# A change to a kernel

A Trainium2 kernel in raw Bass. Each change is traced through the code before it is run; then its result is given, and at the end why.

## The inputs

From the reference program:

~~~python
D_MODEL = 1024
BATCH = 1
SEQ = 256
DEPTH = 1
DEC_BATCH = 8
DEC_SEQ = 8
PAST_LEN = 2048
PAGE_SIZE = 128
N_META = 16
D_MIX = D_MODEL
C_A = D_MIX // 2
HEAD_A = 64
H_A = C_A // HEAD_A
C_B = D_MIX - C_A
CONV_W = 31
D_DECAY_LORA = 64
D_AAA_LORA = 64
D_GATE_LORA = 128
SHIFT_COLS = 3 * C_A + D_DECAY_LORA + D_AAA_LORA + D_GATE_LORA
IN_COLS = SHIFT_COLS + 2 * C_B
N_EXPERTS = 32
TOP_K = 4
D_FF = D_MODEL
SWIGLU_LIMIT = 7.0
SWIGLU_ALPHA = 1.702
MOE_BLOCK = 128
RMS_EPS = 1e-5
LN_EPS = 1e-5
GN_EPS = 64e-5
kernel_name = "rwkv7_conformer_conv_moe_hybrid_step"
~~~

The reference program's inputs, by name, type and shape:

~~~text
x_prompt: float32 [1, 256, 1024]
x_sample: float32 [8, 8, 1024]
state_wkv: float32 [1, 8, 8, 64, 64]
state_shift: float32 [1, 8, 1792]
state_conv: float32 [1, 8, 30, 512]
meta_tokens: float32 [16, 1024]
norm_mix: float32 [1, 1024]
w_in: float32 [1, 1024, 2816]
tshift_mu: float32 [1, 1792]
decay_w0: float32 [1, 512]
decay_w2: float32 [1, 64, 512]
iclr_a0: float32 [1, 512]
iclr_a2: float32 [1, 64, 512]
gate_g2: float32 [1, 128, 512]
k_k: float32 [1, 512]
k_a: float32 [1, 512]
r_k: float32 [1, 8, 64]
lnx_w: float32 [1, 512]
lnx_b: float32 [1, 512]
glu_b: float32 [1, 1024]
dw_weight: float32 [1, 31, 512]
dw_bias: float32 [1, 512]
conv_ln_w: float32 [1, 512]
conv_ln_b: float32 [1, 512]
w_out: float32 [1, 1024, 1024]
norm_ffn: float32 [1, 1024]
w_router: float32 [1, 1024, 32]
b_router: float32 [1, 32]
w_gate: float32 [1, 32, 1024, 1024]
b_gate: float32 [1, 32, 1024]
w_up: float32 [1, 32, 1024, 1024]
b_up: float32 [1, 32, 1024]
w_down: float32 [1, 32, 1024, 1024]
b_down: float32 [1, 32, 1024]
norm_final: float32 [1024]
~~~

## The kernel

This version passes the check below. Parts that the changes do not touch are left out, as marked.

~~~python
from contextlib import ExitStack
import concourse.bass as bass
from concourse import mybir
ALU = mybir.AluOpType
ACT = mybir.ActivationFunctionType
AX = mybir.AxisListType
F32 = mybir.dt.float32
BF16 = mybir.dt.bfloat16
I32 = mybir.dt.int32
U32 = mybir.dt.uint32
P = 128
DM = 1024
KC = DM // P
META, SEQ = 16, 256
NPR = META + SEQ
NSEQ, SL = 8, 8
NSA = NSEQ * SL
NT = NPR + NSA
TILES = [(0, 128), (128, 128), (256, NT - 256)]
CA, CB = 512, 512
NH, HD = 8, 64
NPAIR = NH // 2
# ... lines 23 to 26 left out
NE, TOPK = 32, 4
LIMIT, ALPHA = 7.0, 1.702
RMS_EPS, LN_EPS, GN_EPS = 1e-5, 1e-5, 64e-5
HALF_DECAY = 0.6065306597126334
UNIT = 2048
RING = 8
# ... lines 33 to 43 stand in the diff
LEVELS = [6, 6, 6, 6, 4, 3]
EXTP = HIST + NPR
EXTS = HIST + SL
def build(nc, a):
    ctx = ExitStack()
    with ctx:
        stage_sems = []
        def sem(name):
            return ctx.enter_context(nc.semaphore(name))
        def lsem(name):
            stage_sems.append(nc.alloc_semaphore(name))
            return stage_sems[-1]
# ... lines 56 to 59 left out
        bank = ctx.enter_context(nc.psum_tensor("bank", [P, 8, 512], F32))
        ring = ctx.enter_context(nc.sbuf_tensor("ring", [P, RING, UNIT], F32))
        arena_words = 36800
        arena = ctx.enter_context(nc.sbuf_tensor("arena", [P, arena_words], F32))
        cursor = [0]
        def shaped(v, *shape):
            if len(shape) == 2:
                return v.rearrange("p (a b) -> p a b", b=shape[1])
            if len(shape) == 3:
                return v.rearrange("p (a b c) -> p a b c", b=shape[1], c=shape[2])
            return v
        def take(*shape, dt=F32):
            n = 1
            for d in shape:
                n *= d
            words = (n + 1) // 2 if dt == BF16 else n
            v = arena[:, cursor[0]:cursor[0] + words]
            cursor[0] += words
            assert cursor[0] <= arena_words, (cursor[0], arena_words)
            if dt != F32:
                v = v.bitcast(dt)
            return shaped(v, *shape)
        def b3(ap, n):
            return ap.unsqueeze(2).broadcast_to([ap.shape[0], ap.shape[1], n])
        def b2(ap, n):
            return ap.unsqueeze(1).broadcast_to([ap.shape[0], n, ap.shape[1]])
        ident = take(P)
# ... lines 87 to 104 left out
        gffn = take(KC)
        small = take(64)
# ... lines 107 to 109 left out
        blocktab = take(NBLK + 2, dt=I32)
        Zc = take(NPAIR, HD)
        ZBD = take(NPAIR, P)
        mixer_start = cursor[0]
        rT, kT, vT, ldT, kkT, bT, gT, bonT, yT, zT = [take(4, NT) for _ in range(10)]
        zsBD = take(NSEQ * NPAIR, P)
        mixer_end = cursor[0]
# ... lines 117 to 119 left out
        unit_landed = [sem(f"unit_landed{i}") for i in range(RING)]
        unit_used = sem("unit_used")
        out_stored = sem("out_stored")
        stores = [0]
        def slot(t, n):
            return ring[:, t % RING, :].rearrange("p (c n) -> p c n", n=n)
        def load_unit(sp, t):
            if t >= RING:
                sp.wait_ge(unit_used, t - RING + 1)
            if t < UNITS_IN:
                n = IN_ORDER[t]
                src = a["w_in"][0].rearrange("(c p) n -> p c n", p=P)[:, :, n * 256:(n + 1) * 256]
                sp.dma_start(slot(t, 256), src).then_inc(unit_landed[t % RING], 16)
            else:
                u = OUT_ORDER[t - UNITS_IN]
                src = a["w_out"][0].rearrange("(c p) n -> p c n", p=P)[:, 2 * u:2 * u + 2, :]
                sp.dma_start(slot(t, DM), src).then_inc(unit_landed[t % RING], 16)
        def wait_unit(eng, t):
            eng.wait_ge(unit_landed[t % RING], 16 * (t // RING + 1))
# ... lines 139 to 142 left out
        def chain(eng, s):
            n = [0]
            def link(ins):
                n[0] += 1
                ins.then_inc(s, 1)
                eng.wait_ge(s, n[0])
            return link
        cursor[0] = mixer_end
# ... lines 151 to 197 left out
        ms_ready = lsem("ms_ready")
        rms_ready = lsem("rms_ready")
        xn_ready = lsem("xn_ready")
        x_turned = lsem("x_turned")
# ... lines 202 to 233 left out
        def wait_proj(eng, n):
            if n % 2:
                eng.wait_ge(unit_used, n // 2 + 1)
            else:
                eng.wait_ge(proj_first, n // 2 + 1)
        with nc.Block() as block:
            @block.sync
            def _(sp):
# ... lines 242 to 261 left out
                sp.dma_start(a["conv_sample"][0][:, 0:HIST - SL, :],
                             a["state_conv"][0][:, SL:HIST, :]).then_inc(out_stored, 16)
# ... lines 264 to 266 left out
                sp.dma_start(a["shift_prompt"][0, 0].rearrange("(b p) -> b p", p=P),
                             lastT[0:NBA, :]).then_inc(out_stored, 16)
                sp.dma_start(a["shift_sample"][0].rearrange("s (b p) -> (s b) p", p=P),
                             lastT[NBA:NBA * (1 + NSEQ), :]).then_inc(out_stored, 16)
                sp.wait_ge(cout_copied, 2)
                sp.dma_start(a["conv_prompt"][0, 0], cpT[0:HIST, :]).then_inc(out_stored, 16)
                for s in range(NSEQ):
                    sp.dma_start(a["conv_sample"][0, s, HIST - SL:HIST, :],
                                 csT[SL * s:SL * s + SL, :]).then_inc(out_stored, 16)
                sp.wait_ge(out_stored, 16 * (4 + NSEQ))
# ... lines 277 to 312 left out
            def _(act):
                at = 0
# ... lines 315 to 476 left out
            def _(dve):
# ... lines 478 to 508 left out
                for i, (t0, n) in enumerate(TILES):
                    link(V.tensor_tensor_reduce(out=junk[0:n, :], in0=xt[0:n, i, :], in1=xt[0:n, i, :], scale=1.0,
                                                scalar=0.0, op0=ALU.mult, op1=ALU.add,
                                                accum_out=small[0:n, 8 + i:9 + i]))
# ... lines 513 to 554 left out
                for i, cb in enumerate(a_order):
                    b = i % 2
                    dst = [rT, kT, vT][cb // 4][:, cb % 4, :] if cb < 12 else lor_in[:, cb - 12, :]
# ... lines 558 to 593 left out
        cursor[0] = mixer_end
# ... lines 595 to 622 left out
        flat = arena[:, mixer_start:mixer_start + 6 * 4 * NT]
# ... lines 624 to 642 left out
        S = {n: lsem("scan_" + n) for n in names}
# ... lines 644 to 653 left out
        def scan_block(g):
# ... lines 655 to 657 left out
            with nc.Block() as block:
# ... lines 659 to 707 left out
                def _(act):
                    A = nc.scalar
# ... lines 710 to 775 left out
                def _(pe):
# ... lines 777 to 872 left out
                    def finish_y(q, c):
                        pe.wait_ge(S["unbd_ready"], c + 1)
                        y_part(q, bufs[q]["UnBD"], bufs[q]["M2T"], start=False, stop=True).then_inc(S["y_done"], 1)
# ... lines 876 to 887 left out
                    for q, c in prompt:
# ... lines 889 to 903 left out
                        pe.wait_ge(S["x_ready"], whole[c])
# ... lines 905 to 908 left out
                        mm.then_inc(S["u_done"], 1)
# ... lines 910 to 918 left out
                    if pair[1] == 5:
# ... lines 920 to 929 left out
                        pe.wait_ge(S["x_ready"], whole[c])
# ... lines 931 to 942 left out
                        mm.then_inc(S["u_done"], 1)
# ... lines 944 to 948 left out
                        mm.then_inc(S["y_done"], 1)
# ... lines 950 to 961 left out
                def _(dve):
# ... lines 963 to 1004 left out
                        V.tensor_tensor(b["A"], b2(identc, NPAIR), b["tmp"], ALU.subtract)\
# ... lines 1006 to 1027 left out
                    for q, c in enumerate(pair):
# ... lines 1029 to 1033 left out
                        if c == 5:
# ... lines 1035 to 1037 left out
                            V.tensor_tensor(zT, zT, b2(zvar, 4), ALU.mult).then_inc(S["z_normed"], 1)
# ... lines 1039 to 1058 left out
                        else:
# ... lines 1060 to 1063 left out
                            for j in range(NPAIR):
                                V.tensor_tensor(shaped(Ux[:, j, :], NSEQ, HD), b2(b["Un"][:, j, :], NSEQ),
                                                b3(seqrow, HD), ALU.mult).then_inc(S["ux_ready"], 1)
                            dve.wait_ge(S["z_sig"], 1)
                            V.tensor_tensor(zT, zT, zsq, ALU.mult).then_inc(S["zT_ready"], 1)
                            dve.wait_ge(S["y_done"], 6)
# ... lines 1070 to 1072 left out
                            for j, bi in enumerate((0, 3, 2, 1)):
                                dve.wait_ge(S["zs_done"], j + 1)
                                zn = shaped(zso[:, j, :], NSEQ, HD)
                                for i in range(2):
                                    last = V.tensor_tensor(
                                        half(zn, i), half(shaped(bk(q, bi), NSEQ, HD), i),
                                        zs[64 * i:64 * i + 64, :, j, 64 * i:64 * i + 64], ALU.add)
                                last.then_inc(S["state_sum"], 1)
                                dve.wait_ge(S["state_sum"], 6 + j)
                                V.tensor_tensor(zn, zn, b3(b["eL"][:, j, SL - 1:C:SL], HD), ALU.mult)\
                                    .then_inc(S["zso_ready"], 1)
# ... lines 1084 to 1176 stand in the diff
            def _(sp):
                sp.dma_start(acc[0:META, 0, :], a["meta_tokens"]).then_inc(F["acc_in"], 16)
                sp.dma_start(acc[META:P, 0, :], a["x_prompt"][0, 0:P - META, :]).then_inc(F["acc_in"], 16)
                sp.dma_start(acc[:, 1, :], a["x_prompt"][0, P - META:2 * P - META, :]).then_inc(F["acc_in"], 16)
                sp.dma_start(acc[0:META, 2, :], a["x_prompt"][0, 2 * P - META:SEQ, :]).then_inc(F["acc_in"], 16)
                sp.dma_start(acc[META:META + NSA, 2, :],
                             a["x_sample"].rearrange("s t d -> (s t) d")).then_inc(F["acc_in"], 16)
                sp.dma_start(wr, a["w_router"][0].rearrange("(c p) e -> p c e", c=KC)).then_inc(F["wr_in"], 16)
                sp.dma_start(brow, a["b_router"].broadcast_to([P, NE])).then_inc(F["wr_in"], 16)
                sp.dma_start(gffn2, a["norm_ffn"][0].rearrange("(c p) -> p c", c=KC),
                             allow_slow_non_contiguous=True).then_inc(F["wr_in"], 16)
                sp.dma_start(gffn, a["norm_ffn"][0].rearrange("(p c) -> p c", c=KC)).then_inc(F["gffn_in"], 16)
                for i, nm in enumerate(("b_gate", "b_up", "b_down")):
# ... lines 1190 to 1207 stand in the diff
                        sp.dma_start(a["y_prompt"][0, 0:P - META, :], acc[META:P, 0, :]).then_inc(out_stored, 16)
                    elif i == 1:
                        sp.dma_start(a["y_prompt"][0, P - META:2 * P - META, :], acc[:, 1, :])\
                            .then_inc(out_stored, 16)
                    else:
                        sp.dma_start(a["y_prompt"][0, 2 * P - META:SEQ, :], acc[0:META, 2, :])\
                            .then_inc(out_stored, 16)
                        sp.dma_start(a["y_sample"].rearrange("s t d -> (s t) d"), acc[META:META + NSA, 2, :])\
                            .then_inc(out_stored, 16)
                sp.wait_ge(out_stored, 16 * (stores[0] + 9 + 4))
            @block.gpsimd
            def _(pool):
                T = nc.gpsimd
                T.memset(lgT[0:NE, :], 0.0).then_inc(F["lgt_zeroed"], 1)
# ... lines 1222 to 1228 left out
                pstep(T.tensor_copy(bias3[2 * NE:3 * NE], brows[0:NE]))
                nc.gpsimd.sem_inc(F["bias_ready"], 1)
            @block.scalar
            def _(act):
                A = nc.scalar
# ... lines 1234 to 1285 stand in the diff
                        .then_inc(F["fin_root"], 1)
            @block.tensor
            def _(pe):
# ... lines 1289 to 1296 left out
                for u in range(UNITS_OUT):
# ... lines 1298 to 1302 left out
                    def add_chunk(i, c):
                        t0, n = TILES[i]
                        cc = 2 * OUT_ORDER[u] + c
# ... lines 1306 to 1311 left out
                    if u < UNITS_OUT - 1:
# ... lines 1313 to 1318 left out
                        mm.then_inc(unit_used, 1)
                    else:
                        for i in range(3):
                            add_chunk(i, 0)
                            add_chunk(i, 1).then_inc(F["wout_tile"] if i < 2 else unit_used, 1)
                pe.wait_ge(F["yvar_ready"], 4)
                for i, (t0, n) in enumerate(TILES):
                    pe.wait_ge(F["acc_ready"], 2 * i + 2)
                    for hb in range(2):
                        for c in range(4):
                            mm = M.transpose(bank[:, H2_BANKS[i] + hb, c * P:c * P + n],
# ... lines 1330 to 1340 stand in the diff
                for i in range(3):
                    mm = M.transpose(bank[:, 7, NE * i:NE * i + NE], lgT[0:NE, i * P:i * P + P], ident[0:NE, 0:NE])
                mm.then_inc(F["logits_done"], 1)
                def turn_states(groups):
                    for n in groups:
                        if n >= 2:
                            pe.wait_ge(F["st_copied"], n - 1)
                        for q in range(4):
                            src = zso[:, n // 2, C * (4 * (n % 2) + q):C * (4 * (n % 2) + q) + C] if n < 8 \
# ... lines 1350 to 1356 stand in the diff
                    for k in range(i):
                        M.matmul(o, onesbf, maskbf[:, k, :], start=(k == 0), stop=False)
                    M.matmul(o, tribf[0:n, :], maskbf[0:n, i, :], start=(i == 0), stop=True)
                for i, (t0, n) in enumerate(TILES):
# ... lines 1361 to 1434 stand in the diff
                link = chain(dve, F["dstep"])
                for j in range(4):
# ... lines 1437 to 1440 left out
                V.tensor_tensor(ysq, yT, yT, ALU.mult).then_inc(F["y_squared"], 1)
# ... lines 1442 to 1454 left out
                link(V.tensor_tensor(yT, yT, bonT, ALU.add))
                V.tensor_tensor(yT, yT, gT, ALU.mult).then_inc(F["yT_ready"], 1)
# ... lines 1457 to 1462 stand in the diff
                        dve.wait_ge(F["wout_tile"], i + 1)
                    else:
                        dve.wait_ge(unit_used, UPRE)
                    for hb in range(2):
                        o = acc[0:n, i, 512 * hb:512 * hb + 512]
                        V.tensor_tensor(o, o, bank[0:n, 2 * i + hb, :], ALU.add).then_inc(F["acc_ready"], 1)
# ... lines 1469 to 1483 stand in the diff
                                                  small[:, 28 + i:29 + i], brow, ALU.mult, ALU.add)
                link(last)
# ... lines 1486 to 1498 left out
                def over_k(dst, src):
                    v = src.rearrange("p (i k) e -> p i k e", k=TOPK)
                    link(V.tensor_tensor(dst, v[:, :, 0, :], v[:, :, 1, :], ALU.add))
                    for k in range(2, TOPK):
# ... lines 1503 to 1508 stand in the diff
                link(V.tensor_scalar(rankm, rankm, -1.0, None, ALU.add))
                link(V.tensor_copy(cnt, bank[:, 3, NE * 3:NE * 4]))
                V.memset(blockbase[:, 0:NE], 0.0)
                link(V.tensor_copy(blocktab[:, 0:NE], exp_iota))
                def expert_of(n):
                    return dve.value_load(blocktab[0:1, bass.ds(n, 1)], min_val=0, max_val=NE - 1)
                def make_p(n, e, stepped):
                    stepped(V.tensor_scalar(rk, rankm[:, :, bass.ds(e, 1)], blockbase[:, bass.ds(n, 1)], None,
                                            ALU.subtract))
                    for i, (t0, m) in enumerate(TILES):
                        last = V.tensor_scalar(Pm[0:m, i, :], slot_iota[0:m, :], rk[0:m, i:i + 1], None,
                                               ALU.is_equal)
                    last.then_inc(F["p_ready"], 1)
                def make_pg(e):
                    for i, (t0, m) in enumerate(TILES):
# ... lines 1524 to 1542 stand in the diff
                    link(V.tensor_tensor(esum, esum, eg[:, :, k], ALU.add))
                link(V.reciprocal(erec, esum))
                link(V.tensor_tensor(eg, eg, b3(erec, TOPK), ALU.mult))
                for i in range(3):
                    h = hot[:, TOPK * i:TOPK * i + TOPK, :]
                    last = V.tensor_tensor(h, h, b3(eg[:, i, :], NE), ALU.mult)
# ... lines 1549 to 1556 stand in the diff
                link(V.tensor_copy(incA, extra))
                src, dst = incA, incB
                for d in (1, 2, 4, 8, 16):
                    V.tensor_copy(dst[:, 0:d], src[:, 0:d])
                    link(V.tensor_tensor(dst[:, d:NE], src[:, d:NE], src[:, 0:NE - d], ALU.add))
                    src, dst = dst, src
# ... lines 1563 to 1576 left out
                V.tensor_copy(blocktab[:, NE:NE + NOVER], sel3[:, 0:NOVER, 0])
                V.memset(blockbase[:, NE + NOVER:NBLK], 8192.0)
                V.memset(blocktab[:, NE + NOVER:NBLK], 0)
# ... lines 1580 to 1623 stand in the diff
                                    ALU.mult, ALU.add).then_inc(F["fin_ms"], 1)
                for i, (t0, n) in enumerate(TILES):
                    dve.wait_ge(F["fin_root"], i + 1)
                    link(V.reciprocal(small[0:n, 44 + i:45 + i], small[0:n, 36 + i:37 + i]))
                    V.scalar_tensor_tensor(acc[0:n, i, :], acc[0:n, i, :], small[0:n, 44 + i:45 + i], gfin[0:n, :],
# ... lines 1629 to 1646 left out
    for name, shape in _OUTS:
# ... lines 1648 to 1651 left out
~~~

## The check

Each version is built for the chip and then run in the instruction-level simulator with its race detector on. The run must end, and the outputs must be finite and agree with the reference within bounds. A version can fail by a data race, a semaphore race, a deadlock, NaN or inf, wrong values, a read of memory that it has not written, or a refusal by the build. The simulator fills memory that was never written with NaN and refuses most reads of bytes that still belong to an earlier tile.

## Change 1, to the kernel above

~~~diff
--- before.py
+++ after.py
@@ -33,11 +33,9 @@
 UNITS_IN = 11
 UNITS_OUT = 4
 UPRE = UNITS_IN + UNITS_OUT
-UPAIR = 24
 C = 64
 NOVER = 20
 NBLK = NE + NOVER + 2
-PAIRS, OPAIRS = NE // 2, NOVER // 2
 OUT_ORDER = [2, 3, 0, 1]
 IN_ORDER = [7, 9, 8, 10, 6, 2, 3, 0, 1, 4, 5]
 CHUNKS = [0, 64, 128, 192, 256, NPR]
@@ -1084,93 +1082,109 @@
         for g in range(3):
             scan_block(g)
         next_stage()
-        cursor[0] = mixer_end
-        acc = take(3, DM)
-        hp = take(3, DM)
-        gfin = take(DM)
-        brows_at = cursor[0]
-        xg = take(512)
-        xT = take(4, 2, C)
-        t1 = take(512)
-        u1 = take(512)
-        sg = take(512)
-        sw = take(512)
-        aT = take(4, 2, C)
-        ys = take(512)
-        brows = arena[:, brows_at:brows_at + 3 * DM].rearrange("p (w d) -> p w d", w=3)
-        bmid = take(3, DM, dt=BF16)
-        Pm = take(3, C)
-        Pg = take(3, 2, C)
-        PgT = take(3, P)
-        rk = take(3)
-        esel = take(C, dt=BF16)
-        gjunk = arena[:, cursor[0]:cursor[0] + DM]
-        cursor[0] += DM
-        assert cursor[0] <= arena_words
-        flat = arena[:, mixer_start:mixer_start + 8 * 4 * NT]
-        sout = shaped(zsBD.rearrange("p a b -> p (a b)"), NSEQ * NPAIR, P)
-        zpT = shaped(flat[:, 7488:8000], NPAIR, P)
-        ysq = shaped(flat[:, 4096:4096 + 4 * NT], 4, NT)
-        h2T = shaped(flat[:, 0:KC * NT], KC, NT)
-        at = [KC * NT]
+        def at_word(o, *shape, dt=F32):
+            n = 1
+            for d in shape:
+                n *= d
+            words = (n + 1) // 2 if dt == BF16 else n
+            assert mixer_start + o + words <= arena_words
+            v = arena[:, mixer_start + o:mixer_start + o + words]
+            if dt != F32:
+                v = v.bitcast(dt)
+            return shaped(v, *shape)
+        h2T = at_word(0, KC, NT)
+        brows = at_word(0, 3, DM)
+        bmid = at_word(3072, 3, DM, dt=BF16)
+        rest = [at_word(2688, DM), at_word(3712, DM)]
+        xT = at_word(2688, KC, C)
+        aT = at_word(3200, 4, 2, C)
+        ys = at_word(3712, 512)
+        sw = at_word(4224, 4, P)
+        PgT = at_word(4736, 3, P)
+        wr = at_word(5120, KC, NE)
+        brow = at_word(5376, NE)
+        gffn2 = at_word(5408, KC)
+        square = at_word(8064, DM)
+        hot = at_word(8064, 3 * TOPK, NE)
+        sel3 = at_word(8448, 3 * NOVER, NE)
+        sout = [at_word(10752 + 512 * n if n < 4 else 512 * (n - 4), 4, P) for n in range(8)]
+        zpT = at_word(12800, NPAIR, P)
+        ysq = at_word(13440, 4, NT)
+        hi = at_word(13440, 3, KC, P, dt=BF16)
+        mid = at_word(14976, 3, KC, P, dt=BF16)
+        fin = at_word(13440, 3, DM)
+        gfin = at_word(16512, DM)
+        EXT_AT = 17536
+        acc = at_word(25728, 3, DM)
+        lo = at_word(28800, 3, KC, P, dt=BF16)
+        lgT = at_word(30336, 3 * P)
+        t1 = at_word(30336, 512)
+        u1 = at_word(30848, 512)
+        sg = at_word(31360, 512)
+        Pg = at_word(31872, 3, 2, C)
+        Pm = at_word(32256, 3, C, dt=BF16)
+        esel = at_word(32352, C, dt=BF16)
+        rk = at_word(32384, 3)
+        rsb = at_word(2048, 3, 3 * P, dt=BF16)
+        over = [7488]
         def bit(*shape, dt=F32):
             n = 1
             for d in shape:
                 n *= d
-            words = (n + 1) // 2 if dt == BF16 else n
-            v = flat[:, at[0]:at[0] + words]
-            at[0] += words
-            assert at[0] <= 4096
-            if dt != F32:
-                v = v.bitcast(dt)
-            return shaped(v, *shape)
-        wr = bit(KC, NE)
-        brow = bit(NE)
-        gffn2 = bit(KC)
-        lgT = ys[:, 0:3 * P]
+            v = at_word(over[0], *shape, dt=dt)
+            over[0] += (n + 1) // 2 if dt == BF16 else n
+            assert over[0] <= 8064
+            return v
         logits = bit(3, NE)
         top = bit(3, 8)
-        topi = bit(3, 8, dt=U32)
+        topi = bit(3, 8).bitcast(U32)
         topf = bit(3, 8)
         eg = bit(3, TOPK)
         esum = bit(3)
         erec = bit(3)
-        hot = shaped(flat[:, 4096:4096 + 3 * TOPK * NE], 3 * TOPK, NE)
+        rres = bit(3)
+        rspl = bit(3, 4, dt=BF16)
         mask = bit(3, NE)
         maskbf = bit(3, NE, dt=BF16)
         cnt, extra, incA, incB, exc = [bit(NE) for _ in range(5)]
-        over_at = mixer_start + 6 * 4 * NT
-        sel3 = shaped(arena[:, over_at:over_at + 3 * NOVER * NE], 3 * NOVER, NE)
-        step_n = [0]
         F = {n: lsem("f_" + n) for n in [
             "acc_in", "brows_in", "wr_in", "gffn_in", "gfin_in",
             "ymean_done", "y_centered", "y_squared", "yvar_done", "yvar_ready", "yroot_ready", "yT_ready", "dstep",
-            "st_turned", "st_copied", "wout_tile", "acc_ready", "ssq_ready", "ms_ready", "rms_ready", "hp_ready",
+            "st_turned", "st_copied", "wout_tile", "acc_ready", "ssq_ready", "ms_ready", "rms_ready",
+            "hi_ready", "rest_ready", "mid_ready", "lo_ready", "rspl_ready", "rsb_ready",
             "h2_turned", "h2T_ready", "wrg_ready", "lt_done", "lt_ready", "logits_done", "top_ready", "eg_ready",
             "mask_ready", "rank_done", "tab_ready", "bias_ready",
-            "p_ready", "pg_ready", "esel_ready", "xg_done", "xg_ready", "x_turned", "x_ready", "g_done", "u_done",
+            "p_ready", "pg_ready", "esel_ready", "x_done", "x_ready", "g_done", "u_done",
             "t1_ready", "sg_ready", "act_ready", "a_turned", "aT_ready", "y_done", "ys_ready", "pgt_done",
             "pgt_ready", "cmb_done", "cmb_read", "mstep", "pstep", "fin_ms", "fin_root", "fin_ready", "lgt_zeroed"]}
-        def gate_src(w, e, u):
-            return w[0][bass.ds(e, 1)].rearrange("o (p c) n -> p (o c) n", c=KC)[:, 2 * u:2 * u + 2, :]
-        def down_src(w, e, u):
-            return w[0][bass.ds(e, 1)].rearrange("o (c p) n -> p (o c) n", p=P)[:, 2 * u:2 * u + 2, :]
-        UNITS = [(w, h, u) for h in range(2) for w in ("w_gate", "w_up", "w_down") for u in range(4)]
-        def load_expert_unit(sp, it, n, experts):
-            w, h, u = UNITS[n]
-            src = (down_src if w == "w_down" else gate_src)(a[w], experts[h], u)
-            sp.wait_ge(unit_used, it * UPAIR + (UPRE + n - RING + 1))
-            sp.dma_start(slot(UPRE + n, DM), src).then_inc(unit_landed[(UPRE + n) % RING], 16)
+        EXT_SLOTS = 4
+        EU = 12
+        landed = unit_landed + [lsem(f"ext_landed{i}") for i in range(EXT_SLOTS)]
+        SLOT = [7, 0, 1, 2, 8, 9, 10, 11, 3, 4, 5, 6]
+        EARLIER = [sum(1 for t in range(UPRE) if t % RING == s) if s < RING else 0 for s in range(RING + EXT_SLOTS)]
+        LAST_USE = [max([t + 1 for t in range(UPRE) if t % RING == s], default=0) if s < RING else 0
+                    for s in range(RING + EXT_SLOTS)]
+        def unit_tile(n):
+            s = SLOT[n]
+            v = ring[:, s, :] if s < RING else at_word(EXT_AT + (s - RING) * UNIT, UNIT)
+            return v.rearrange("p (c n) -> p c n", n=DM)
+        def unit_src(e, n):
+            w = a[("w_gate", "w_up", "w_down")[n // 4]][0][bass.ds(e, 1)]
+            u = n % 4
+            if n < 8:
+                return w.rearrange("o (p c) n -> p (o c) n", c=KC)[:, 2 * u:2 * u + 2, :]
+            return w.rearrange("o (h p c) n -> h p (o c) n", h=2, c=4)[u // 2][:, 2 * (u % 2):2 * (u % 2) + 2, :]
+        def start_unit(sp, e, n):
+            sp.dma_start(unit_tile(n), unit_src(e, n)).then_inc(landed[SLOT[n]], 16)
         def wait_expert_unit(pe, it, n):
-            t = UPRE + n
-            pe.wait_ge(unit_landed[t % RING], it * (16 * UPAIR // RING) + 16 * (t // RING + 1))
-        CMB_BANKS = [6, 7, 0, 1, 6, 7]
+            pe.wait_ge(landed[SLOT[n]], it * 16 + 16 * (EARLIER[SLOT[n]] + 1))
+        CMB_BANKS = [0, 1, 6, 7, 3, 2]
         H2_BANKS = [6, 0, 2]
-        def over_pairs(eng, body):
+        def over_blocks(eng, body):
             n_over = eng.value_load(blocktab[0:1, NBLK:NBLK + 1], min_val=0, max_val=NOVER)
             with eng.If(n_over > 0):
-                with eng.Fori(PAIRS, PAIRS + OPAIRS) as it:
-                    with eng.If(n_over > (it - PAIRS) * 2):
+                with eng.Fori(NE, NE + NOVER) as it:
+                    with eng.If(n_over > it - NE):
                         body(it)
         with nc.Block() as block:
             @block.sync
@@ -1190,18 +1204,21 @@
                     sp.dma_start(brows[0:NE, i, :], a[nm][0]).then_inc(F["brows_in"], 16)
                 sp.dma_start(gfin, a["norm_final"].rearrange("(o d) -> o d", o=1).broadcast_to([P, DM]))\
                     .then_inc(F["gfin_in"], 16)
-                for n in range(UPAIR):
-                    load_expert_unit(sp, 0, n, (0, 1))
-                with sp.Fori(1, PAIRS) as it:
-                    for n in range(UPAIR):
-                        load_expert_unit(sp, it, n, (it * 2, it * 2 + 1))
+                for n in range(EU):
+                    if LAST_USE[SLOT[n]]:
+                        sp.wait_ge(unit_used, LAST_USE[SLOT[n]])
+                    start_unit(sp, 0, n)
+                with sp.Fori(1, NE) as it:
+                    for n in range(EU):
+                        sp.wait_ge(unit_used, it * EU + (UPRE + n + 1 - EU))
+                        start_unit(sp, it, n)
                 def body(it):
-                    es = [sp.value_load(blocktab[0:1, bass.ds(it * 2 + h, 1)], min_val=0, max_val=NE - 1)
-                          for h in range(2)]
-                    for n in range(UPAIR):
-                        load_expert_unit(sp, it, n, es)
+                    e = sp.value_load(blocktab[0:1, bass.ds(it, 1)], min_val=0, max_val=NE - 1)
+                    for n in range(EU):
+                        sp.wait_ge(unit_used, it * EU + (UPRE + n + 1 - EU))
+                        start_unit(sp, e, n)
                 sp.wait_ge(F["tab_ready"], 1)
-                over_pairs(sp, body)
+                over_blocks(sp, body)
                 for i in range(3):
                     sp.wait_ge(F["fin_ready"], i + 1)
                     if i == 0:
@@ -1234,52 +1251,61 @@
                 for j in range(4):
                     act.wait_ge(F["yvar_ready"], j + 1)
                     A.activation(ysq[:, j, :], ysq[:, j, :], ACT.Sqrt).then_inc(F["yroot_ready"], 1)
+                def split_mid(i):
+                    n = TILES[i][1]
+                    act.wait_ge(F["rest_ready"], i + 1)
+                    A.copy(mid[0:n, i], rest[i % 2][0:n, :].rearrange("t (c p) -> t c p", c=KC))\
+                        .then_inc(F["mid_ready"], 1)
+                act.wait_ge(F["bias_ready"], 1)
                 for i, (t0, n) in enumerate(TILES):
                     act.wait_ge(F["acc_ready"], 2 * i + 2)
-                    A.activation(hp[0:n, i, :], acc[0:n, i, :], ACT.Square, accum_out=small[0:n, 24 + i:25 + i])\
-                        .then_inc(F["ssq_ready"], 1)
+                    A.copy(hi[0:n, i], acc[0:n, i, :].rearrange("t (p c) -> t c p", c=KC)).then_inc(F["hi_ready"], 1)
                     act.wait_ge(F["h2_turned"], 2 * i + 2)
                     A.copy(h2T[:, 4:8, t0:t0 + n], shaped(bank[:, H2_BANKS[i] + 1, :], 4, P)[:, :, 0:n])\
                         .then_inc(F["h2T_ready"], 1)
+                    if i:
+                        act.wait_ge(F["ssq_ready"], i)
+                    A.activation(square[0:n, :], acc[0:n, i, :], ACT.Square, accum_out=small[0:n, 24 + i:25 + i])\
+                        .then_inc(F["ssq_ready"], 1)
+                    if i < 2:
+                        split_mid(i)
                 act.wait_ge(F["ms_ready"], 1)
                 A.activation(small[:, 20:23], small[:, 16:19], ACT.Sqrt).then_inc(F["rms_ready"], 1)
                 act.wait_ge(F["lgt_zeroed"], 1)
                 act.wait_ge(F["lt_done"], 2)
                 A.copy(lgT[0:NE, 0:NT], bank[0:NE, 6, 0:NT]).then_inc(F["lt_ready"], 1)
+                split_mid(2)
+                act.wait_ge(F["rspl_ready"], 1)
+                for s in range(3):
+                    A.copy(rsb[:, s, :].rearrange("t (i q) -> t i q", q=P), b3(rspl[:, s, 0:3], P))\
+                        .then_inc(F["rsb_ready"], 1)
                 act.wait_ge(F["top_ready"], 1)
                 A.activation(eg, eg, ACT.Exp).then_inc(F["eg_ready"], 1)
                 for n in range(9):
-                    if n == 6:
-                        act.wait_ge(F["xg_done"], 1)
-                        A.copy(xg, bank[:, 3, :]).then_inc(F["xg_ready"], 1)
                     act.wait_ge(F["st_turned"], n + 1)
-                    dst = sout[0:C, 4 * n:4 * n + 4, :] if n < 8 else zpT[0:C, :, :]
+                    dst = sout[n][0:C, :, :] if n < 8 else zpT[0:C, :, :]
                     A.copy(dst, shaped(bank[0:C, n % 2, :], 4, P)).then_inc(F["st_copied"], 1)
                 act.wait_ge(F["st_copied"], 9)
                 for j in range(NPAIR):
+                    both = at_word(10752 + 1024 * j if j < 2 else 1024 * (j - 2), NSEQ, P)
                     for h in range(2):
                         act.dma_start(a["wkv_sample"][0][:, 2 * j + h].rearrange("s v k -> v s k"),
-                                      sout[0:C, NSEQ * j:NSEQ * j + NSEQ, C * h:C * h + C]).then_inc(out_stored, 16)
+                                      both[0:C, :, C * h:C * h + C]).then_inc(out_stored, 16)
                 act.dma_start(a["wkv_prompt"][0, 0].rearrange("h v k -> v h k"),
                               zpT[0:C, :, :].rearrange("v j (h k) -> v (j h) k", h=2)).then_inc(out_stored, 16)
-                def block_of(n):
+                def body(n):
                     act.wait_ge(F["t1_ready"], n + 1)
                     A.activation(sg, t1, ACT.Sigmoid, scale=ALPHA).then_inc(F["sg_ready"], 1)
-                    act.wait_ge(F["xg_done"], n + 2)
-                    A.copy(xg, bank[:, 3, :]).then_inc(F["xg_ready"], 1)
                     act.wait_ge(F["a_turned"], n + 1)
                     A.copy(aT.rearrange("p m h s -> p (m h s)"), bank[:, 4, :]).then_inc(F["aT_ready"], 1)
+                    act.wait_ge(F["pgt_done"], n + 1)
+                    A.copy(PgT.rearrange("p i t -> p (i t)")[:, 0:NT], bank[:, 3, 0:NT]).then_inc(F["pgt_ready"], 1)
                     act.wait_ge(F["y_done"], n + 1)
                     A.copy(ys, bank[:, 2, :]).then_inc(F["ys_ready"], 1)
-                    act.wait_ge(F["pgt_done"], n + 1)
-                    A.copy(PgT.rearrange("p i t -> p (i t)")[:, 0:NT], bank[:, 4, 0:NT]).then_inc(F["pgt_ready"], 1)
-                def body(it):
-                    for h in range(2):
-                        block_of(it * 2 + h)
-                with act.Fori(0, PAIRS) as it:
+                with act.Fori(0, NE) as it:
                     body(it)
                 act.wait_ge(F["tab_ready"], 1)
-                over_pairs(act, body)
+                over_blocks(act, body)
                 for i, (t0, n) in enumerate(TILES):
                     act.wait_ge(F["fin_ms"], i + 1)
                     A.activation(small[0:n, 36 + i:37 + i], small[0:n, 32 + i:33 + i], ACT.Sqrt)\
@@ -1330,11 +1356,11 @@
                                              acc[0:n, i, (4 * hb + c) * P:(4 * hb + c + 1) * P], ident[0:n, 0:n])
                         mm.then_inc(F["h2_turned"], 1)
                     if i >= 1:
-                        lo = 0 if i == 1 else TILES[2][0]
+                        lo_t = 0 if i == 1 else TILES[2][0]
                         pe.wait_ge(F["wrg_ready"], 1)
                         pe.wait_ge(F["h2T_ready"], 2 * i + 2)
                         for c in range(KC):
-                            mm = M.matmul(bank[0:NE, 6, lo:t0 + n], wr[:, c, :], h2T[:, c, lo:t0 + n],
+                            mm = M.matmul(bank[0:NE, 6, lo_t:t0 + n], wr[:, c, :], h2T[:, c, lo_t:t0 + n],
                                           start=(c == 0), stop=(c == KC - 1))
                         mm.then_inc(F["lt_done"], 1)
                 pe.wait_ge(F["lt_ready"], 1)
@@ -1350,7 +1376,7 @@
                                 else Zc[:, q, :]
                             mm = M.transpose(bank[0:C, n % 2, q * P:q * P + P], src, ident)
                         mm.then_inc(F["st_turned"], 1)
-                turn_states(range(4))
+                turn_states(range(6))
                 pe.wait_ge(F["mask_ready"], 1)
                 for i, (t0, n) in enumerate(TILES):
                     o = bank[:, 3, NE * i:NE * i + NE]
@@ -1361,74 +1387,74 @@
                     mm = M.matmul(bank[:, 3, NE * 3:NE * 4], onesbf[0:n, :], maskbf[0:n, i, :],
                                   start=(i == 0), stop=(i == 2))
                 mm.then_inc(F["rank_done"], 1)
-                turn_states(range(4, 6))
-                pe.wait_ge(F["hp_ready"], 3)
-                def gather(n):
-                    pe.wait_ge(F["p_ready"], n + 1)
-                    for i, (t0, m) in enumerate(TILES):
-                        for hb in range(2):
-                            mm = M.matmul(bank[64 * hb:64 * hb + 64, 3, :], Pm[0:m, i, :],
-                                          hp[0:m, i, 512 * hb:512 * hb + 512], start=(i == 0), stop=(i == 2))
-                    mm.then_inc(F["xg_done"], 1)
-                def turn_x(n):
-                    pe.wait_ge(F["xg_ready"], n + 1)
-                    for m in range(4):
-                        mm = M.transpose(bank[:, 5, m * P:m * P + P], xg[:, m * P:m * P + P], ident)
-                    mm.then_inc(F["x_turned"], 1)
+                turn_states(range(6, 9))
+                def gather(chunks):
+                    for c in chunks:
+                        for k, part in enumerate((hi, mid, lo)):
+                            for i, (t0, m) in enumerate(TILES):
+                                mm = M.matmul(bank[:, 5, C * c:C * c + C], part[0:m, i, c, :], Pm[0:m, i, :],
+                                              start=(k == 0 and i == 0), stop=(k == 2 and i == 2))
+                    return mm
+                def gather_scale():
+                    for s in range(3):
+                        for i, (t0, m) in enumerate(TILES):
+                            mm = M.matmul(bank[:, 4, 0:C], rsb[0:m, s, P * i:P * i + P], Pm[0:m, i, :],
+                                          start=(s == 0 and i == 0), stop=(s == 2 and i == 2))
+                    return mm
                 def product(it, first, b, tokens, w3):
                     for u in range(4):
                         wait_expert_unit(pe, it, first + u)
-                        w = slot(UPRE + first + u, DM)
+                        w = unit_tile(first + u)
                         for c in range(2):
                             cc = 2 * u + c
                             for hb in range(2):
-                                mm = M.matmul(bank[64 * hb:64 * hb + 64, b, :], tokens[:, cc % 4, cc // 4, :],
+                                mm = M.matmul(bank[64 * hb:64 * hb + 64, b, :], tokens(cc),
                                               w[:, c, 512 * hb:512 * hb + 512], start=(cc == 0), stop=False)
                         mm.then_inc(unit_used, 1)
+                    if w3 == 0:
+                        pe.wait_ge(F["esel_ready"], it + 1)
                     for hb in range(2):
                         mm = M.matmul(bank[64 * hb:64 * hb + 64, b, :], esel[0:3 * NE, :],
                                       bias3[0:3 * NE, w3, 512 * hb:512 * hb + 512], start=False, stop=True)
                     return mm
-                def block_of(it, h):
-                    n = it * 2 + h
+                def body(n):
                     pe.wait_ge(F["x_ready"], n + 1)
-                    pe.wait_ge(F["esel_ready"], n + 1)
+                    pe.wait_ge(F["cmb_read"], n * 6 + 1)
+                    product(n, 0, 0, lambda cc: xT[:, cc, :], 0).then_inc(F["g_done"], 1)
                     pe.wait_ge(F["cmb_read"], n * 6 + 2)
-                    product(it, 12 * h, 0, xT, 0).then_inc(F["g_done"], 1)
-                    product(it, 12 * h + 4, 1, xT, 1).then_inc(F["u_done"], 1)
-                    gather(n + 1)
+                    product(n, 4, 1, lambda cc: xT[:, cc, :], 1).then_inc(F["u_done"], 1)
+                    pe.wait_ge(F["p_ready"], n + 2)
+                    gather(range(0, 6))
                     pe.wait_ge(F["act_ready"], n + 1)
                     for m in range(4):
-                        mm = M.transpose(bank[:, 4, m * P:m * P + P], sw[:, m * P:m * P + P], ident)
+                        mm = M.transpose(bank[:, 4, m * P:m * P + P], sw[:, m, :], ident)
                     mm.then_inc(F["a_turned"], 1)
-                    turn_x(n + 1)
+                    pe.wait_ge(F["pg_ready"], n + 1)
+                    pe.wait_ge(F["cmb_read"], n * 6 + 5)
+                    for i, (t0, m) in enumerate(TILES):
+                        mm = M.transpose(bank[:, 3, i * P:i * P + m], Pg[0:m, i, :, :], ident[0:m, 0:m])
+                    mm.then_inc(F["pgt_done"], 1)
                     pe.wait_ge(F["aT_ready"], n + 1)
-                    product(it, 12 * h + 8, 2, aT, 2).then_inc(F["y_done"], 1)
-                    pe.wait_ge(F["pg_ready"], n + 1)
+                    pe.wait_ge(F["cmb_read"], n * 6 + 6)
+                    product(n, 8, 2, lambda cc: aT[:, cc % 4, cc // 4, :], 2).then_inc(F["y_done"], 1)
+                    gather(range(6, 8))
+                    gather_scale().then_inc(F["x_done"], 1)
+                    pe.wait_ge(F["pgt_ready"], n + 1)
+                    pe.wait_ge(F["ys_ready"], n + 1)
                     for i, (t0, m) in enumerate(TILES):
-                        mm = M.transpose(bank[:, 4, i * P:i * P + m], Pg[0:m, i, :, :], ident[0:m, 0:m])
-                    mm.then_inc(F["pgt_done"], 1)
-                    pe.wait_ge(F["ys_ready"], n + 1)
-                    pe.wait_ge(F["pgt_ready"], n + 1)
-                    for i, (t0, m) in enumerate(TILES):
-                        if i == 0:
-                            pe.wait_ge(F["cmb_read"], n * 6 + 4)
-                        if i == 2:
-                            pe.wait_ge(F["cmb_read"], n * 6 + 6)
                         for hb in range(2):
                             M.matmul(bank[0:m, CMB_BANKS[2 * i + hb], :], PgT[64 * hb:64 * hb + 64, i, 0:m],
                                      ys[64 * hb:64 * hb + 64, :], start=True, stop=True).then_inc(F["cmb_done"], 1)
-                def body(it):
-                    for h in range(2):
-                        block_of(it, h)
-                gather(0)
-                turn_states(range(6, 9))
-                turn_x(0)
+                pe.wait_ge(F["p_ready"], 1)
+                pe.wait_ge(F["lo_ready"], 3)
+                pe.wait_ge(F["rsb_ready"], 3)
+                gather(range(8))
+                gather_scale().then_inc(F["x_done"], 1)
                 pe.wait_ge(F["st_copied"], 9)
-                with pe.Fori(0, PAIRS) as it:
+                with pe.Fori(0, NE) as it:
                     body(it)
                 pe.wait_ge(F["tab_ready"], 1)
-                over_pairs(pe, body)
+                over_blocks(pe, body)
             @block.vector
             def _(dve):
                 V = nc.vector
@@ -1457,6 +1483,19 @@
                 dve.wait_ge(F["wr_in"], 48)
                 V.tensor_tensor(wr, wr, b3(gffn2, NE), ALU.mult).then_inc(F["wrg_ready"], 1)
                 link(V.memset(small[:, 24:27], 0.0))
+                dve.sem_inc(F["cmb_read"], 6)
+                def split_rest(i):
+                    n = TILES[i][1]
+                    dve.wait_ge(F["hi_ready"], i + 1)
+                    V.tensor_tensor(rest[i % 2][0:n, :].rearrange("t (c p) -> t c p", c=KC),
+                                    acc[0:n, i, :].rearrange("t (p c) -> t c p", c=KC), hi[0:n, i],
+                                    ALU.subtract).then_inc(F["rest_ready"], 1)
+                def split_lo(i):
+                    n = TILES[i][1]
+                    dve.wait_ge(F["mid_ready"], i + 1)
+                    V.tensor_tensor(lo[0:n, i], rest[i % 2][0:n, :].rearrange("t (c p) -> t c p", c=KC),
+                                    mid[0:n, i], ALU.subtract).then_inc(F["lo_ready"], 1)
+                dve.wait_ge(F["bias_ready"], 1)
                 dve.wait_ge(F["acc_in"], 16 * 5)
                 for i, (t0, n) in enumerate(TILES):
                     if i < 2:
@@ -1469,15 +1508,21 @@
                     dve.wait_ge(F["h2_turned"], 2 * i + 1)
                     V.tensor_copy(h2T[:, 0:4, t0:t0 + n], shaped(bank[:, H2_BANKS[i], :], 4, P)[:, :, 0:n])\
                         .then_inc(F["h2T_ready"], 1)
+                    if i < 2:
+                        split_rest(i)
+                    if i == 1:
+                        split_lo(0)
+                split_rest(2)
                 dve.wait_ge(F["ssq_ready"], 3)
                 V.tensor_scalar(small[:, 16:19], small[:, 24:27], 1.0 / DM, RMS_EPS, ALU.mult, ALU.add)\
                     .then_inc(F["ms_ready"], 1)
+                split_lo(1)
                 dve.wait_ge(F["rms_ready"], 1)
                 link(V.reciprocal(small[:, 28:31], small[:, 20:23]))
-                for i, (t0, n) in enumerate(TILES):
-                    V.tensor_scalar(hp[0:n, i, :].rearrange("t (c p) -> t c p", c=KC),
-                                    acc[0:n, i, :].rearrange("t (p c) -> t c p", c=KC),
-                                    small[0:n, 28 + i:29 + i], None, ALU.mult).then_inc(F["hp_ready"], 1)
+                link(V.tensor_copy(rspl[:, 0, 0:3], small[:, 28:31]))
+                link(V.tensor_tensor(rres, small[:, 28:31], rspl[:, 0, 0:3], ALU.subtract))
+                link(V.tensor_copy(rspl[:, 1, 0:3], rres))
+                V.tensor_tensor(rspl[:, 2, 0:3], rres, rspl[:, 1, 0:3], ALU.subtract).then_inc(F["rspl_ready"], 1)
                 dve.wait_ge(F["logits_done"], 1)
                 for i in range(3):
                     last = V.scalar_tensor_tensor(logits[:, i, :], bank[:, 7, NE * i:NE * i + NE],
@@ -1503,6 +1548,7 @@
                         link(V.tensor_tensor(dst, dst, v[:, :, k, :], ALU.add))
                 over_k(mask, hot)
                 V.tensor_copy(maskbf, mask).then_inc(F["mask_ready"], 1)
+                split_lo(2)
                 dve.wait_ge(F["rank_done"], 1)
                 link(V.scalar_tensor_tensor(rankm, bank[:, 3, 0:3 * NE].rearrange("p (i e) -> p i e", e=NE), 1.0,
                                             mask, ALU.add, ALU.mult))
@@ -1524,19 +1570,23 @@
                         last = V.tensor_scalar(Pg[0:m, i], b2(slot_iota[0:m, :], 2), rk[0:m, i:i + 1],
                                                gates[0:m, i, bass.ds(e, 1)], ALU.is_equal, ALU.mult)
                     last.then_inc(F["pg_ready"], 1)
+                def make_esel(e):
                     V.tensor_scalar(esel[0:3 * NE, :], ones[0:3 * NE, 0:C], expert_row[0:3 * NE, bass.ds(e, 1)], None,
                                     ALU.mult).then_inc(F["esel_ready"], 1)
-                def take_x(n):
-                    dve.wait_ge(F["x_turned"], n + 1)
-                    g = gffn.rearrange("p (h m) -> p m h", h=2)
-                    V.tensor_tensor(xT, bank[:, 5, :].rearrange("p (m h s) -> p m h s", m=4, h=2),
-                                    g.unsqueeze(3).broadcast_to([P, 4, 2, C]), ALU.mult).then_inc(F["x_ready"], 1)
+                def take_x(n, stepped):
+                    dve.wait_ge(F["x_done"], n + 1)
+                    stepped(V.tensor_tensor(xT, shaped(bank[:, 5, :], KC, C), b3(gffn, C), ALU.mult))
+                    V.tensor_tensor(xT, xT, b2(bank[:, 4, 0:C], KC), ALU.mult).then_inc(F["x_ready"], 1)
+                pre = [0]
                 def stepped0(ins):
+                    pre[0] += 1
                     ins.then_inc(F["mstep"], 1)
-                    dve.wait_ge(F["mstep"], 1)
-                dve.wait_ge(F["bias_ready"], 1)
+                    dve.wait_ge(F["mstep"], pre[0])
                 e0 = expert_of(0)
                 make_p(0, e0, stepped0)
+                make_esel(e0)
+                dve.wait_ge(F["gffn_in"], 16)
+                take_x(0, stepped0)
                 dve.wait_ge(F["eg_ready"], 1)
                 link(V.tensor_tensor(esum, eg[:, :, 0], eg[:, :, 1], ALU.add))
                 for k in range(2, TOPK):
@@ -1549,8 +1599,6 @@
                 link(last)
                 over_k(gates, hot)
                 make_pg(e0)
-                dve.wait_ge(F["gffn_in"], 16)
-                take_x(0)
                 link(V.tensor_scalar(extra, cnt, float(C), None, ALU.is_gt))
                 for b in range(2, -(-NT // C)):
                     link(V.scalar_tensor_tensor(extra, cnt, float(C * b), extra, ALU.is_gt, ALU.add))
@@ -1580,44 +1628,43 @@
                 link(V.tensor_copy(blocktab[:, NBLK:NBLK + 1], src[:, NE - 1:NE]))
                 V.tensor_tensor(base, base, found[:, :, 0], ALU.add).then_inc(F["tab_ready"], 1)
                 dve.wait_ge(F["tab_ready"], 1)
-                def block_of(n, e_next, stepped):
-                    dve.wait_ge(F["xg_done"], n + 1)
-                    dve.wait_ge(F["esel_ready"], n + 1)
-                    make_p(n + 1, e_next, stepped)
-                    dve.wait_ge(F["g_done"], n + 1)
-                    V.tensor_scalar(t1, bank[:, 0, :], LIMIT, None, ALU.min).then_inc(F["t1_ready"], 1)
-                    dve.wait_ge(F["u_done"], n + 1)
-                    stepped(V.tensor_scalar(u1, bank[:, 1, :], LIMIT, -LIMIT, ALU.min, ALU.max))
-                    stepped(V.scalar_tensor_tensor(u1, u1, 1.0, t1, ALU.add, ALU.mult))
-                    dve.wait_ge(F["sg_ready"], n + 1)
-                    V.tensor_tensor(sw, u1, sg, ALU.mult).then_inc(F["act_ready"], 1)
-                    take_x(n + 1)
-                    dve.wait_ge(F["pgt_done"], n + 1)
-                    make_pg(e_next)
-                    for i, (t0, m) in enumerate(TILES):
-                        for hb in range(2):
-                            k = 2 * i + hb
-                            dve.wait_ge(F["cmb_done"], n * 6 + (k + 1))
-                            o = acc[0:m, i, 512 * hb:512 * hb + 512]
-                            V.tensor_tensor(o, o, bank[0:m, CMB_BANKS[k], :], ALU.add).then_inc(F["cmb_read"], 1)
-                STEPS = 6
+                STEPS = 3
                 def body(it):
                     n = [0]
                     def stepped(ins):
                         n[0] += 1
                         ins.then_inc(F["mstep"], 1)
-                        dve.wait_ge(F["mstep"], it * STEPS + (1 + n[0]))
-                    es = [expert_of(it * 2 + 1), expert_of(it * 2 + 2)]
-                    for h in range(2):
-                        block_of(it * 2 + h, es[h], stepped)
+                        dve.wait_ge(F["mstep"], it * STEPS + (pre[0] + n[0]))
+                    e_next = expert_of(it + 1)
+                    make_p(it + 1, e_next, stepped)
+                    dve.wait_ge(F["g_done"], it + 1)
+                    V.tensor_scalar(t1, bank[:, 0, :], LIMIT, None, ALU.min).then_inc(F["t1_ready"], 1)
+                    dve.wait_ge(F["sg_ready"], it + 1)
+                    V.tensor_tensor(sg, t1, sg, ALU.mult)
+                    dve.wait_ge(F["u_done"], it + 1)
+                    stepped(V.tensor_scalar(u1, bank[:, 1, :], LIMIT, -LIMIT, ALU.min, ALU.max))
+                    V.scalar_tensor_tensor(sw.rearrange("q c p -> q p c"), u1.rearrange("q (p c) -> q p c", c=4), 1.0,
+                                           sg.rearrange("q (p c) -> q p c", c=4), ALU.add, ALU.mult)\
+                        .then_inc(F["act_ready"], 1)
+                    dve.wait_ge(F["pgt_done"], it + 1)
+                    make_pg(e_next)
+                    dve.wait_ge(F["y_done"], it + 1)
+                    make_esel(e_next)
+                    take_x(it + 1, stepped)
+                    for i, (t0, m) in enumerate(TILES):
+                        for hb in range(2):
+                            k = 2 * i + hb
+                            dve.wait_ge(F["cmb_done"], it * 6 + (k + 1))
+                            o = acc[0:m, i, 512 * hb:512 * hb + 512]
+                            V.tensor_tensor(o, o, bank[0:m, CMB_BANKS[k], :], ALU.add).then_inc(F["cmb_read"], 1)
                     assert n[0] == STEPS
-                dve.sem_inc(F["cmb_read"], 4)
-                with dve.Fori(0, PAIRS) as it:
+                with dve.Fori(0, NE) as it:
                     body(it)
-                over_pairs(dve, body)
+                over_blocks(dve, body)
+                link(V.memset(small[:, 40:43], 0.0))
                 dve.wait_ge(F["gfin_in"], 16)
                 for i, (t0, n) in enumerate(TILES):
-                    link(V.tensor_tensor_reduce(out=hp[0:n, i, :], in0=acc[0:n, i, :], in1=acc[0:n, i, :], scale=1.0,
+                    link(V.tensor_tensor_reduce(out=fin[0:n, i, :], in0=acc[0:n, i, :], in1=acc[0:n, i, :], scale=1.0,
                                                 scalar=0.0, op0=ALU.mult, op1=ALU.add,
                                                 accum_out=small[0:n, 40 + i:41 + i]))
                     V.tensor_scalar(small[0:n, 32 + i:33 + i], small[0:n, 40 + i:41 + i], 1.0 / DM, RMS_EPS,
~~~

### Trace

**Step 1. Inventory in diff order.**
- Constants: UPAIR, PAIRS and OPAIRS go.
- Layout: the FFN buffers laid out in this stage are placed by `at_word`. hp, xg and gjunk go; square, hi, mid, lo, rest, rres, rspl, rsb and fin arrive. Pm becomes bf16, and sout is split.
- Semaphores: x_done, split flags, four ext_landed. Weight slots: SLOT, EARLIER, LAST_USE, 12 units per block. CMB_BANKS becomes [0,1,6,7,3,2].
- SP: one expert per trip.
- ACT: hi/mid copies, rsb, state copies, reordered body.
- PE: gather goes directly to transposed form in bank 5, scale in bank 4; the body is reordered.
- DVE: splits, rspl, take_x in two instructions, cmb_read preset 6, STEPS 3, fin.

**Step 2. Address map, in words from mixer_start.** NT = 336, so each of the ten tensors takes 1344: gT 8064, bonT 9408, yT 10752, zT 12096, zsBD 13440..17536.
New ends: brows 3072, bmid 4608, PgT 5120, gffn2 5416, sel3 10368, sout[3] 12800, zpT 13312, hi 14976, mid 16512, gfin 17536, EXT 25728, acc 28800, lo 30336, Pg 32256, Pm 32352, esel 32384, rk 32387. The bits sum to 96+72+12+9+6+96+48+160 = 499, under 576.
The old layout ended at 32355. The new end is 32 words higher. mixer_start is in left-out lines, so the total cannot be formed; growth is 128 bytes. The placement of zso is also left out; the words 5440..7488 were untouched by the old printed layout and remain untouched.

**Step 3. Does h2T (0..2688) or rest (2688..4736) overwrite brows/bmid while the pool reads them?** ACT has `act.wait_ge(F["bias_ready"], 1)` before its tile loop, and DVE has the same before its own. The pool raises it after `pstep(...)`. Closed.

**Step 4. Other reused bytes.**
- square (8064) lies over gT/bonT. ACT writes it after acc_ready, which DVE raises after its last read of gT.
- hi lies over ysq: acc_ready again follows the variance chain.
- sout[0..3] lies over yT/zT, whose PE reads end at unit_used 15, then acc_ready 6, then ACT.
- sout[4..7] and rsb lie over h2T: ACT has passed `lt_done` 2.
- hot lies over square: DVE passed ssq_ready 3.
- rest[0] is refilled at i=2 after `split_lo(0)`, which waited mid_ready 1, so ACT's read is finished.
- t1 lies over lgT: DVE passed logits_done.
- fin lies over hi/mid: the final cmb_done follows the last gather on PE, whose matmuls complete in order, as the Trainium skill's TensorE page states.
- The state DMAs read 0..2048 and 10752..13312; no later printed write lands there.

**Step 5. Prelude liveness.** ACT tile 0 makes hi, takes h2_turned 2, makes square, then waits rest_ready 1; DVE supplies it after hi_ready 1. Tile 1 repeats, then DVE's split_lo(0) finds mid_ready 1. Tile 2: split_rest(2) needs hi_ready 3, which needs only acc_ready 6. ms_ready, rms_ready, rspl_ready and rsb_ready follow. split_mid(2) needs rest_ready 3, already issued. PE turn_states(range(6)) needs st_copied 4, and ACT reaches those copies after top_ready, which needs the logits and DVE's earlier waits, none of them on st_copied. gather(0) needs p_ready 1, lo_ready 3 and rsb_ready 3, none depending on x_done. No cycle.

**Step 6. Weight slots.** Slot 7 had one earlier load, slots 0..6 two, ext none. LAST_USE gives 8, 9, 10, 11 for slots 7, 0, 1, 2 and 12..15 for 3..6. Block 0 waits landed 32, 48 or 16 respectively. Trip it=1, n=0 waits unit_used 16, exactly the consumption of block 0 unit 0; n=11 waits 27. Trip 31, n=0 waits 376 = 15+360+1. Each load follows the use of its slot's preceding load, so one semaphore never counts two in flight.

**Step 7. Index meaning.** hi[t,c,p] = acc[t,8p+c]; the gather yields feature 8p+c, matching gate rows `(p c)` and gffn `(p c)`. For down, rows are 512h+4p+c; sw[q,c,p] holds u1 column 4p+c, and the transpose gives aT[p,c,h,s]. `tokens(cc)` with cc=4 selects m=0, h=1, and unit 2 selects half 1, c=0. The product is (u+1)·(t1·sigmoid), as before.
Three bf16 parts rebuild acc and the scale closely; Pm holds only 0 and 1. The scale factor is broadcast by rsb and multiplied after the gather, equal to scaling first since each slot picks one token.

**Step 8. PSUM reuse.** After the preset of 6, the read of bank index k (1-based) of block n-1 brings cmb_read to 6n+k. Bank 0 waits 6n+1, bank 1 6n+2, bank 3 6n+5 (which covers 6 and 7), bank 2 6n+6. All match CMB_BANKS. For n=0 the preset meets them; banks 0/1 are guarded by st_copied 9, bank 3's rank reads by pg_ready 1.
Bank 4: gather_scale follows aT_ready; the next sw transpose follows act_ready, after take_x. Bank 5: the next gather follows x_ready. Combine into bank 3 waits pgt_ready, bank 2 waits ys_ready, and banks 0/1 follow act_ready. Each chunk's `start` clears bits in bank 5 but only after the previous chunk's group ended, and data stays.

**Step 9. Body liveness and SBUF hazards.** For trip n: make_p(n+1) overwrites Pm after x_done n+1; p_ready becomes n+2, which PE needs. Pg is rewritten after pgt_done n+1, esel after y_done n+1, xT after x_done n+2. PE issues x_done before combining, so DVE's take_x precedes its cmb_done waits without a cycle. ACT order sg, aT, PgT, ys matches PE order.
Is `V.tensor_tensor(sg, t1, sg, ...)` unprotected before the final read? The following `stepped(u1)` increments and waits mstep; DVE's queue is strict FIFO, so that wait covers the earlier write as well. take_x's first write is stepped before the second reads xT.
mstep: pre = 2, three per trip; trip 0 waits 3,4,5, trip 31 waits 96..98. The assertion of 3 holds.

**Step 10. Overflow.** Trip 32+j runs while n_over > j, so trips are contiguous and counters stay exact. Trip 51 reads table entry 52, filled by the memset of columns 52..53.

**Step 11. Operand legality.** take_x has one PSUM tensor input each time; DVE and ACT never write narrow types to PSUM. bf16 gathers pair bf16 with bf16. small[24:27] was zeroed, so rspl is finite in all partitions.

**Step 12. Weighing.** No printed line yields a fault. The riskiest new access is the weight prefetch into EXT and reordered ring slots, closed by `sp.wait_ge(unit_used, it * EU + (UPRE + n + 1 - EU))`. The residual risk lies in left-out temporaries and the arena total. The forecast is a pass.

Verdict before the run: it passes the check (chance of passing: 82 in 100).

### Result

The version passed the check. It also gave the right result on a Trainium2 chip.

## Why change 1 passed

A near version failed with a data race:

~~~text
RaceCondition: Single-core race (core 0)
READ(arena) without proper synchronization with prior op WRITE(arena) which is DVE instruction #1306, but this READ is only synchronized with DVE instructions through #1304.
Prior Instruction I-4488 : DVE TensorTensor wait:S[f_cmb_done]>=R[DVE_tmp_4485] out=[dt.float32@arena_set+30077:[[36800, 128], [1, 512]]] in=[dt.float32@arena_set+30077:[[36800, 128], [1, 512]], dt.float32@bank_set:[[4096, 128], [1, 512]]] op=AluOpType.add  update:S[f_cmb_read]++1
[cut]
~~~

From that version to this one:

~~~diff
--- before.py
+++ after.py
@@ -1662,4 +1662,5 @@
                     body(it)
                 over_blocks(dve, body)
+                link(V.memset(small[:, 40:43], 0.0))
                 dve.wait_ge(F["gfin_in"], 16)
                 for i, (t0, n) in enumerate(TILES):
~~~

The weakest place is the first final `V.tensor_tensor_reduce`, which reads both halves of `acc` tile 0 after the last block's adds. Those adds raise only `cmb_read`, on which DVE never waits.

In the kernel before the change, `CMB_BANKS` reused banks 6 and 7. With `cmb_read` preset to 4, `pe.wait_ge(F["cmb_read"], n * 6 + 6)` therefore proved that both tile 0 adds of the current block were done before the tile 2 products, and DVE's last `cmb_done` wait carried that proof back. The change gives the six products six different banks. Its waits, up to `n * 6 + 6` with a preset of 6, cover only the previous block.

The near version lacks only `link(V.memset(small[:, 40:43], 0.0))`. Its message names the add from `bank_set` at no offset, which is `CMB_BANKS[0]`, tile 0's first half. The reader is cut off; likely it is that reduce. Synchronization stopped at #1304, likely `take_x`'s stepped write, two before #1306.

The memset increments `dstep` and DVE waits for it. VectorE is strict FIFO by the Trainium skill's PSUM page, so the wait covers the earlier adds too. That same-engine reads of fresh writes need ordering comes from the message and the skill's VectorE page. The near version on a chip: not run.

The trace in hindsight. The forecast was right, but its reasons miss the deciding place: no step lists the added memset, the lost within-block `cmb_read` waits, or the final reduce's read of `acc`. Step 8 correctly counts bank reuse yet stops there; step 9 applies the needed FIFO argument only to `sg`.

Step 5 is false in "needs only acc_ready 6": ACT reaches `hi_ready` 3 only after `h2_turned` 4, `ssq_ready` 1 and `rest_ready` 2 as well. There is still no cycle. Step 4 is false in placing `square` over `bonT`: its words 8064 to 9088 lie wholly inside `gT`, which ends at 9408. The ordering it gives for `gT` holds.

Steps 2 and 12 left the arena total open. The message's offset 30077 with bank 0 gives `mixer_start` 30077 - 25728 = 4349, so the end is 36736 of 36800 words. The pass settles that the space fits and that the left-out temporaries caused no reported fault.

To carry over. When a change spreads products over more PSUM banks and drops reuse waits, check whether those waits also ordered the engine's last SBUF adds before its own next read, especially the first read after the loop.
